# A change to a kernel

A Trainium2 kernel in Tile. Each change is traced through the code before it is run; then its result is given, and at the end why.

## The inputs

From the reference program:

~~~python
D_MODEL = 1024
BATCH = 1
SEQ = 512
DEPTH = 1
CTX_LEN = 256
GRID_W = 64
N_MIXERS = 3
CHUNK = 64
Q_BLOCK = 128
EPS = 1e-6
GDN_HEADS = 8
GDN_DK = D_MODEL // GDN_HEADS
GDN_DV = D_MODEL // GDN_HEADS
GDN_CONV = 5
GDN_IN = 2 * GDN_HEADS * GDN_DK + 2 * GDN_HEADS * GDN_DV + 4 * GDN_HEADS
MLSTM_HEADS = 8
MLSTM_DQK = D_MODEL // (2 * MLSTM_HEADS)
MLSTM_DV = D_MODEL // MLSTM_HEADS
MLSTM_IN = 2 * MLSTM_HEADS * MLSTM_DQK + 2 * MLSTM_HEADS * MLSTM_DV + 4 * MLSTM_HEADS
ATTN_HEADS = 8
ATTN_KV_HEADS = 2
ATTN_GROUP = ATTN_HEADS // ATTN_KV_HEADS
ATTN_DH = D_MODEL // ATTN_HEADS
ATTN_IN = (ATTN_HEADS + 2 * ATTN_KV_HEADS) * ATTN_DH
ROPE_THETA = 10000.0
FFN_DIM = ((8 * D_MODEL // 3 + 127) // 128) * 128
FFN_CONV = 3
F32 = jnp.float32
DEPTH_2 = 2
MEM_LEN = 256
MASK_VALUE = -1e30
TINY = 1e-30
A_HEADS = 8
A_NOPE = 64
A_ROPE = 32
A_V = 64
A_Q_RANK = 384
A_KV_RANK = 256
A_QBLOCK = 128
B_HEADS = 8
B_DK = 128
B_DV = 64
B_CHUNK = 16
C_HEADS = 8
C_KV_HEADS = 2
def setup_inputs(seed=0):
    out = dict(first_inputs(seed))
    for name, value in second_inputs(seed + 1).items():
        if name != "x":
            out[name + "_2"] = value
    return out
def setup_inputs(seed=0):
    import zlib
    import numpy as np
    out = dict(_drawn_inputs(seed))
    spreads = {}
    factors = {'c_ctx': 3.87,
     'norm1_g': 5.922,
     'norm2_g': 5.338,
     'ffn_conv_b': 8.0,
     'gdn_norm_g': 8.0,
     'a_gq_2': 8.0,
     'a_gkv_2': 8.0,
     'b_gout_2': 6.671,
     'c_sink_2': 8.0,
     'g_x_2': 8.0,
     'g_mem_2': 8.0,
     'g_ffn_2': 2.676,
     'g_final_2': 2.821}
    for name, (base, spread) in spreads.items():
        noise = np.random.default_rng([zlib.crc32(name.encode()), seed]).standard_normal(out[name].shape)
        drawn = base * np.exp(spread * noise) if base else spread * noise
        out[name] = jnp.asarray(drawn.astype(out[name].dtype))
    for name, factor in factors.items():
        out[name] = (out[name] * factor).astype(out[name].dtype)
    return out
~~~

## The kernel

This version passes the check below. Parts that the changes do not touch are left out, as marked.

~~~python
import math
from contextlib import ExitStack, contextmanager
import numpy as np
import concourse.bass as bass
import concourse.tile as tile
from concourse import mybir
F32 = mybir.dt.float32
F32R = mybir.dt.float32r
BF16 = mybir.dt.bfloat16
I32 = mybir.dt.int32
AF = mybir.ActivationFunctionType
ALU = mybir.AluOpType
AX = mybir.AxisListType
PSUM = bass.MemoryType.PSUM
DRAM = bass.MemoryType.DRAM
P = 128
D = 1024
S = 512
# ... lines 19 to 21 left out
class Prog:
    WR, WH = 3, 2
    def __init__(self, tc, ctx, ins):
        self.tc = tc
        self.nc = tc.nc
        self.ins = ins
# ... lines 28 to 45 stand in the diff
            else:
                self.sm = pool
            yield pool
            self.sm, self.sp = old
    def t(self, tag, bufs, cols=512, dtype=F32, keep=False, pool=None):
        pool = pool or (self.sp if keep else self.sm)
        return pool.tile([P, cols], dtype, tag=tag, name=self.nm(tag), bufs=bufs)
    def xt(self, dtype=F32R):
        return self.xp.tile([P, 512], dtype, tag="X", name=self.nm("X"), bufs=16)
    def small(self, shape, tag, bufs, dtype=F32, pool=None):
        return (pool or self.sm).tile(shape, dtype, tag=tag, name=self.nm(tag), bufs=bufs)
# ... lines 57 to 72 stand in the diff
        i = self.cnt.get(key, 0)
        self.cnt[key] = i + 1
# ... lines 75 to 87 left out
    def split(self, src, tag, bufs, scale=None, n=512, le="v", keep=False, pool=None):
# ... lines 89 to 99 left out
        raw = self.wp.tile([P, 1024], F32, tag="wraw", name=self.nm("wr"), bufs=self.WR)[:, :src.shape[-1]]
# ... lines 101 to 104 left out
        hi = self.wp.tile([P, 1024], F32R, tag="whi", name=self.nm("wh"), bufs=self.WH)[:, :F]
# ... lines 106 to 109 left out
    def wload(self, name, b, F):
        return self.wload_cols(name, b, 0, F)
    WHI_SEQ = "a"
    WLO_SEQ = "v"
    def mm3(self, ps, w, x, start, stop):
        nc = self.nc
        wh, wl = w
        xh, xl = x
        nc.tensor.matmul(ps, wh, xh, start=start, stop=False)
        nc.tensor.matmul(ps, wh, xl, start=False, stop=False)
        nc.tensor.matmul(ps, wl, xh, start=False, stop=stop)
    def gemm_block(self, ps, w, X, C, c0, kt, n=512, k0=0, first=True, last=True):
# ... lines 122 to 127 left out
    def strip(self, name, b, X, n=512):
        ps = self.ps()[:, :n]
        self.gemm_block(ps, self.wload(name, b, 1024), X, P, 0, 8, n=n)
        return ps
    def rows_gemm(self, name, b0, X, pst):
        nc = self.nc
        for kb in range(4):
            wh, wl = self.wload(name, b0 + kb, 1024)
            for t, ps in enumerate(pst):
                for k in range(2):
                    xh, xl = X[kb * 2 + k]
                    s, f = kb == 0 and k == 0, kb == 3 and k == 1
                    c = slice(k * 512, k * 512 + 512)
                    ts = slice(t * P, t * P + P)
                    nc.tensor.matmul(ps, xh[:, ts], wh[:, c], start=s, stop=False)
                    nc.tensor.matmul(ps, xh[:, ts], wl[:, c], start=False, stop=False)
                    nc.tensor.matmul(ps, xl[:, ts], wh[:, c], start=False, stop=f)
# ... lines 145 to 155 left out
        self.cstt = self.cst.tile([P, self.ins["cst"].shape[1]], F32, tag="cstt", name="cstt")
# ... lines 157 to 168 left out
    def rsqrt(self, src, n, y, m, t, parts=1):
        nc = self.nc
        w = src.shape[-1] // parts
        cols = [tuple(a[:, i * w:i * w + w] for a in (src, y, m, t)) for i in range(parts)]
        for s_, y_, m_, t_ in cols:
            if parts == 1:
                nc.scalar.activation(y_, s_, AF.Ln, scale=1.0 / n, bias=self.eps[:y.shape[0]])
            nc.vector.tensor_scalar(m_, s_, 1.0 / n, EPS, ALU.mult, ALU.add)
            if parts > 1:
                nc.scalar.activation(y_, m_, AF.Ln)
            nc.scalar.activation(y_, y_, AF.Exp, scale=-0.5)
        for s_, y_, m_, t_ in cols:
            nc.vector.scalar_tensor_tensor(t_, y_, -0.5, m_, ALU.mult, ALU.mult)
            nc.vector.tensor_tensor(t_, t_, y_, ALU.mult)
            nc.vector.scalar_tensor_tensor(y_, t_, 1.5, y_, ALU.add, ALU.mult)
        return y
    def rsqrt_small(self, src, n, width):
        y, m, t = (self.sp.tile([P, 16], F32, tag="rq" + c, name=self.nm("rq"), bufs=4)[:, :width] for c in "ymt")
        return self.rsqrt(src, n, y, m, t), m
    def square_add(self, acc, x, last=False, scale=1.0):
        nc = self.nc
        n = x.shape[-1]
        sq = self.t("sq", 3, keep=True)[:, :n]
        nc.scalar.activation(sq, x, AF.Square, scale=scale)
# ... lines 193 to 197 left out
        ps = self.ps("a")[:, :width]
        self.nc.tensor.matmul(ps, self.ones, acc, start=True, stop=True)
# ... lines 200 to 202 left out
        ps = self.ps("a")[:, :ntile]
# ... lines 204 to 210 left out
        nc.scalar.activation(a, a, AF.Ln, bias=self.one)
# ... lines 212 to 214 left out
def blocks(w, cols, C, kt=None):
# ... lines 216 to 233 left out
def rope_tables():
    half = 16
    inv = (np.float32(10000.0) ** (-np.arange(half, dtype=np.float32) / np.float32(half))).astype(np.float32)
# ... lines 237 to 256 left out
def second_constants():
# ... lines 258 to 264 left out
    big = np.stack([cos, sin, ssin, np.concatenate([onehot, mask, np.zeros((95, 512), np.float32)])]).astype(np.float32)
# ... lines 266 to 269 left out
    st = np.ones(512, np.float32)
# ... lines 271 to 285 left out
    order, at = [], {}
    def put(name, cols):
        at[name] = len(order) // 128
# ... lines 289 to 310 left out
def second_arrays(ins):
# ... lines 312 to 318 left out
    order, at = w2cols()
    for l in range(2):
# ... lines 321 to 335 left out
        out[f"w_out{l}"] = blocks(g["w_out"][l], np.arange(1024), 128)
        out[f"x_wq{l}"] = blocks(g["x_wq"][l], np.arange(1024), 128)
        out[f"x_wk{l}"] = blocks(g["x_wkv"][l], np.arange(1024), 128)
        wv = g["x_wkv"][l][:, 1024:]
        out[f"x_wv{l}"] = np.ascontiguousarray(
            wv.reshape(4, 2, 128, 2, 512).transpose(3, 0, 2, 1, 4).reshape(8, 128, 1024))
        out[f"x_wo{l}"] = blocks(g["x_wo"][l], np.arange(1024), 128)
        ff = np.stack([blocks(g["f_w1"][l], np.arange(2816), 128), blocks(g["f_w3"][l], np.arange(2816), 128)], 1)
        out[f"f_w13{l}"] = np.ascontiguousarray(ff.reshape(44, 128, 1024))
        out[f"f_w2{l}"] = blocks(g["f_w2"][l], np.arange(1024), 128)
    return out
def second_vectors(v, ins):
    g = {k[:-2]: np.asarray(a) for k, a in ins.items() if k.endswith("_2")}
    for l in range(2):
        for n in ("g_mix", "a_gq", "a_gkv", "g_x", "g_mem", "g_ffn"):
            v.add(f"{n}{l}", fcols(g[n][l]))
        v.add(f"gout{l}", np.concatenate([g["b_gout"][l]] * 2).reshape(128, 1))
# ... lines 353 to 356 left out
def first_arrays(ins):
# ... lines 358 to 362 left out
    cols = []
    for h in range(8):
        for part in (1, 0, 2):
# ... lines 366 to 394 left out
    same = (i[:, None] // 64) == (i[None, :] // 64)
# ... lines 396 to 411 left out
def mem_norm(p, raw, new, tmp):
    nc = p.nc
    p.mem_rk = p.cst.tile([P, 256], F32, tag="mem_rk", name="mem_rk")
    p.mem_rc = p.cst.tile([P, 2], F32, tag="mem_rc", name="mem_rc")
    S = []
    for k in range(0, 8, 2):
        sq = new()
        nc.scalar.activation(sq, pairs(p, raw(), k), AF.Square)
        S += [sq[:, :256], sq[:, 256:]]
    ps = p.ps()
# ... lines 422 to 429 left out
    p.kd = [[p.dram([P, 512], "kd") for h in range(4)] for l in range(2)]
    p.vd = [[[p.dram([P, 512], "vd") for n in range(2)] for t in range(2)] for l in range(2)]
def mem_split(p, l, raw, new):
    X = []
    for k in range(0, 8, 2):
        r, hi, lo = pairs(p, raw(), k), new(), new()
        for i in range(2):
            c = slice(i * 256, i * 256 + 256)
            g = p.col(f"g_mem{l}")[:, k + i:k + i + 1]
            p.nc.scalar.activation(hi[:, c], r[:, c], AF.Identity, scale=g)
            p.nc.vector.scalar_tensor_tensor(lo[:, c], r[:, c], g, f32(hi[:, c]), MULT, SUB)
            X.append((hi[:, c], lo[:, c]))
    return X
def mem_keys(p, l, X, m, out):
    ps = p.strip(f"x_wk{l}", m, X, n=256)
    p.nc.vector.tensor_tensor(out, ps, p.mem_rk, MULT)
    p.nc.sync.dma_start(p.kd[l][m // 2][:, (m % 2) * 256:(m % 2) * 256 + 256], out)
def mem_values(p, l, X, n, out):
    pst = [p.ps() for _ in range(2)]
    p.rows_gemm(f"x_wv{l}", n * 4, X, pst)
    for t in range(2):
        f = out()
        p.nc.scalar.activation(f, pst[t], AF.Identity, scale=p.mem_rc[:, t:t + 1])
        p.nc.sync.dma_start(p.vd[l][t][n], f)
def window_bias(p, new):
    nc = p.nc
    t5, rel = new(), [new(), new()]
    for dst, src in ((t5, p.ins["big"][3]), (rel[0], p.ins["rel"][0]), (rel[1], p.ins["rel"][1])):
        nc.sync.dma_start(dst, src)
    def rest():
        p.relrow = []
        for h in range(8):
# ... lines 462 to 464 left out
            row = new()
# ... lines 466 to 475 left out
def lower_bounds(p):
    nc = p.nc
    d, pz, na, sp = (p.cst.tile([P, 16], F32, tag=f"lb_{n}", name=f"lb_{n}") for n in ("d", "pz", "na", "sp"))
# ... lines 479 to 482 left out
    nc.scalar.activation(sp, na, AF.Ln, bias=p.one)
# ... lines 484 to 503 left out
    def __init__(self, p, gain, keep=False):
        self.p, self.gain, self.keep = p, gain, keep
        self.acc = None
        self.pre = None
        self.X, self.x, self.xd = [], [], []
# ... lines 509 to 529 left out
        self.last = p.square_add(None, x)
# ... lines 531 to 536 left out
    def done(self, cols=False):
        p = self.p
        p.xd = self.xd
        p.X = self.X
# ... lines 541 to 550 left out
    ps = p.strip(name, b, p.X)
# ... lines 552 to 554 left out
def softmax_rows(p, src, scale, negm, den, width, pool=None):
    pr = p.t("e", 3, 512, pool=pool)[:, :width]
    p.nc.scalar.activation(pr, src, AF.Exp, bias=negm, scale=scale, accum_out=den)
# ... lines 558 to 562 left out
def side_by_side(p, ps, out, scale=None):
# ... lines 564 to 566 left out
    src = ps.rearrange("p (h c) -> p h c", c=64)
# ... lines 568 to 571 left out
        nc.scalar.activation(hi, src, AF.Identity, scale=scale)
# ... lines 573 to 576 left out
    at = G.at
# ... lines 578 to 589 left out
    z, rq = rank(at["cq"], 3, 384, "z")
# ... lines 591 to 599 left out
    ps = p.strip(w_in, at["kr"], p.X)
# ... lines 601 to 606 left out
        R = half[1 - i]
# ... lines 608 to 613 left out
        ps = p.ps()
        ts = slice(t * P, t * P + P)
# ... lines 616 to 636 left out
    for pr in range(4):
# ... lines 638 to 655 left out
        Y = p.t("x", 3, keep=True)
# ... lines 657 to 690 left out
    at = G.at
# ... lines 692 to 710 left out
        O = p.ps("o")
        Y = p.t("x", 3, keep=True)
# ... lines 713 to 767 left out
    at = G.at
    w_in = f"w_in{l}"
    hgrn_consts(p, pools)
    pst = [p.ps("a"), p.ps("a"), p.ps("b"), p.ps("b")]
# ... lines 772 to 793 left out
    mm = nc.tensor.matmul
# ... lines 795 to 805 left out
        nc.scalar.activation(a, a, AF.Ln, bias=p.one)
# ... lines 807 to 826 left out
        nc.scalar.activation(b, b, AF.Exp, scale=-1.0)
# ... lines 828 to 845 left out
        for i, src in enumerate((qd[d], kend[d])):
# ... lines 847 to 881 left out
    bc = lambda a: a.unsqueeze(1).broadcast_to([P, 4, P])
# ... lines 883 to 901 left out
    ps = p.ps("o")
# ... lines 903 to 906 left out
        mm(ps, v, ah, start=jt == 0, stop=False)
        mm(ps, v, al, start=False, stop=jt == 3)
    nc.scalar.copy(O, ps[64:])
    nc.vector.tensor_tensor(O, ps[:64], O, ADD)
def branch(p, l, G, pool, n):
    nc = p.nc
    bi = "abc".index(n)
    Y = [p.split(p.load(d, "yl", 2, pool=pool), "ys", 8, le="g", pool=pool) for d in G.y[n]]
# ... lines 915 to 929 left out
def out_proj(p, name, Y, gain, kt=8, keep=False, cols=False):
    R = Resid(p, gain, keep)
    if p.r1d is not None:
        R.pre = p.col("fnorm"), p.load(p.r1d, "z", 3, keep=True)
        p.r1d = None
    for m in range(8):
        ps = p.ps()
# ... lines 937 to 943 left out
def cross(p, l):
    nc = p.nc
    V = [[p.split(p.load(p.vd[l][t][n], "kvl", 2), "V", 8, le="g") for n in range(2)] for t in range(2)]
    Y = []
# ... lines 948 to 979 left out
def ffn(p, l):
    nc = p.nc
    U = []
    for m in range(22):
# ... lines 984 to 988 left out
        U.append(p.split(z1, "U", 44, le="g"))
    return U
def layer(p, l):
    G = Box()
# ... lines 993 to 1002 stand in the diff
        p.stage = f"br{l}"
# ... lines 1004 to 1006 left out
        with p.pool(f"win{l}"):
            p.stage = f"win{l}"
            window(p, l, G)
        with p.pool(f"M{l}"):
            p.stage = f"br{l}"
            for n in "ac":
                M = branch(p, l, G, br, n)
            p.stage = f"wo{l}"
            out_proj(p, f"w_out{l}", M, p.col(f"g_x{l}"))
    with p.pool(f"cr{l}"):
        p.stage = f"cr{l}"
        Y = cross(p, l)
        p.stage = f"xo{l}"
        out_proj(p, f"x_wo{l}", Y, p.col(f"g_ffn{l}"))
    with p.pool(f"ffn{l}"):
        p.stage = f"ffn{l}"
        U = ffn(p, l)
        p.stage = f"f2{l}"
        if l == 0:
            out_proj(p, f"f_w2{l}", U, p.col("g_mix1"), kt=22, cols=True)
        else:
            R = out_proj(p, f"f_w2{l}", U, None, kt=22, keep=True)
            final(p, R)
def final(p, R):
    nc = p.nc
    p.stage = "fin"
    for k in range(8):
        t = R.x[k]
# ... lines 1035 to 1040 stand in the diff
    def __init__(self, p, row):
        nc = p.nc
# ... lines 1043 to 1047 left out
        for i, (n, row) in enumerate((("c", row), ("c_ctx", rowc))):
            nc.vector.tensor_tensor(sc[:, :, i], p.col(n), p.sigmoid(p.col(n), a[:, 8 * i:8 * i + 8]), MULT)
            for q in range(2):
                ps = p.ps("ab"[i])
                for j in range(4):
                    dg = p.t("dg", 4, P)
                    nc.vector.tensor_scalar(dg, p.ident, sc[:, q * 4 + j, i:i + 1], None, MULT)
                    nc.tensor.matmul(ps[:, j * P:j * P + P], p.ones, dg, start=True, stop=True)
# ... lines 1056 to 1065 stand in the diff
                                                 (dst if o else p.col("b_mod"))[:, j:j + 1], MULT, ADD,
                                                 accum_out=dst[:, j:j + 1])
    def by_tensor(self):
        p, nc = self.p, self.p.nc
        ps = p.ps("o")
        for j in range(7):
            w = p.wraw(p.ins["w_mods"][j])
# ... lines 1073 to 1075 left out
        for i, dst in enumerate((p.modl, p.modc)):
            nc.vector.tensor_tensor(dst[:, 9:16], v[:, :, i], p.col("b_mod")[:, 9:16], ADD)
# ... lines 1078 to 1081 left out
def modulated(p, x, r, a, b, new, tmp, pack=1):
    nc = p.nc
    n = r.shape[-1]
    X = []
# ... lines 1086 to 1112 left out
def gates(p, H, C, gd):
    nc = p.nc
    w = p.wload("gdn_in", 24, 1024)
    pl, pc = p.ps(), p.ps()
# ... lines 1117 to 1123 left out
        src = bcx[:32, t * P:t * P + P] if t < 2 else bl[:32, (t - 2) * P:(t - 2) * P + P]
# ... lines 1125 to 1127 left out
    new = lambda n, s=sh: gd.pool.tile(s, F32, tag="gt" + n, name="gt" + n, bufs=1)
# ... lines 1129 to 1134 left out
    nc.scalar.activation(na, na, AF.Ln, bias=p.one)
# ... lines 1136 to 1141 left out
    nc.scalar.activation(na, na, AF.Ln, bias=p.one)
# ... lines 1143 to 1148 left out
    gd.beta, gd.g = beta, g
    ps = p.ps("a")
# ... lines 1151 to 1158 left out
    gd.e, gd.dl = ex[:, 0], ex[:, 1]
    gd.al = [ex[:, 2], ex[:, 3]]
    gd.rki = new("rki", [P, NT, 8])
    gd.rq = new("rq", [P, 4, 8])
    gd.rb, gd.kd = new("rb"), new("kd")
# ... lines 1164 to 1173 left out
    for src, dst, n in segs:
        nc.scalar.activation(dst, src, AF.Identity, scale=wc(2))
# ... lines 1176 to 1181 left out
    nc.scalar.activation(a, a, AF.Exp, scale=-1.0)
    nc.scalar.activation(a, a, AF.Ln, bias=p.one)
# ... lines 1184 to 1187 left out
def head_prep(p, h, H, C, gd, grp):
# ... lines 1189 to 1196 left out
        pc = p.ps()
# ... lines 1198 to 1200 left out
        sq = p.t("cs", 3, L0 + 512)[:, :n]
# ... lines 1202 to 1209 left out
    ps = p.ps("a")
# ... lines 1211 to 1224 left out
    for d in range(2):
        G = p.t("G", 2, 384)
        nc.gpsimd.tensor_tensor(six(G), gd.g[:, :, d, h:h + 1].broadcast_to([P, NT, 64]),
                                gd.c("gge" if d else "gle").unsqueeze(1).broadcast_to([P, NT, 64]), MULT)
        ps = p.ps("a")[:, :384]
        nc.tensor.matmul(ps, gd.c("lt" if d else "gt"), G, start=True, stop=False)
        nc.tensor.matmul(six(ps), gd.identb, gd.negm[d].unsqueeze(1).broadcast_to([P, NT, 64]), start=False, stop=True)
# ... lines 1232 to 1245 left out
    qk = p.ps("a")
# ... lines 1247 to 1257 left out
    def tiles(ps, o, src, t0, n):
        for t in range(n):
            nc.tensor.transpose(ps[:, o + t * P:o + t * P + P], src[:, tcol(t0 + t):tcol(t0 + t) + P], p.ident)
# ... lines 1261 to 1266 left out
    ps, kt = p.ps("b"), p.t("kv", 3)
# ... lines 1268 to 1270 left out
    ps, vt = p.ps("b"), p.t("kv", 3)
# ... lines 1272 to 1274 left out
    ps, kv = p.ps("b"), p.t("kv", 3)
# ... lines 1276 to 1285 left out
    g.dk, g.dv = p.dram([NT, P, 2, P], "dk"), p.dram([NT, P, 2, P], "dv")
    g.dq, g.dQK = p.dram([P, 2, 512], "dq"), p.dram([P, 2, 4, 2, 64], "dQK")
# ... lines 1288 to 1291 left out
def inverses(p, grp):
# ... lines 1293 to 1296 left out
    sq = lambda a: a.rearrange("p (j i) -> p j i", j=32)
    X, nb = (p.t(f"i{c}", 1, 1024, pool=pool) for c in "xn")
    nc.gpsimd.memset(nb[32:64], 0.0)
    for d in range(2):
        nc.sync.dma_start(X[rows[d]], grp.dN[d].rearrange("h t q j i -> (h t q) (j i)"))
    nc.scalar.mul(nb[rows[0]], X[rows[0]], -1.0)
    nc.scalar.mul(sq(nb)[rows[1]], sq(X)[rows[1]].rearrange("p j i -> p i j"), -1.0)
    nc.gpsimd.memset(X[:n], 0.0)
    nc.gpsimd.memset(X[:n, ::33], 1.0)
    nv, xv = sq(nb)[:n], sq(X)[:n]
    for k in range(31, 0, -1):
        t = p.t("it", 1, 384, pool=pool)[:n, :k * (32 - k)].rearrange("p (j c) -> p j c", j=k)
# ... lines 1309 to 1315 stand in the diff
    nc.scalar.copy(sq(tr)[rows[1]], sq(X)[rows[1]].rearrange("p j i -> p i j"))
    for d in range(2):
        R_, T_ = (X, tr) if d == 0 else (tr, X)
        nc.sync.dma_start(grp.dR[d][0].rearrange("h t q j i -> (h t q) (j i)"), R_[rows[d]])
        nc.sync.dma_start(grp.dR[d][1].rearrange("h t q j i -> (h t q) (j i)"), T_[rows[d]])
        first = 0 if d == 0 else 1
        for h in range(2):
            nc.gpsimd.memset(grp.R[d][h], 0.0)
            for q in range(4):
                qs = slice(q * 32, q * 32 + 32)
# ... lines 1326 to 1338 stand in the diff
    for d in range(2):
        for c in range(2):
            rb, ra = c * 64 + (d == 1) * 32, c * 64 + (d == 0) * 32
# ... lines 1342 to 1348 stand in the diff
    h0 = grp.i * 2
    v3 = lambda a: a.rearrange("p (h c) -> p h c", h=2)
    hc = lambda h: slice(h * P, h * P + P)
# ... lines 1352 to 1365 stand in the diff
        for h in range(2):
# ... lines 1367 to 1373 stand in the diff
            nc.scalar.copy(s.wq[:, :, c, half(c)], pw[:, :, c])
        if t >= 2:
# ... lines 1376 to 1390 stand in the diff
                mm(ps[half(c), hc(h)], s.wq[:, h, c, half(c)], S0[:, hc(h)], start=True, stop=True)
            else:
                mm(ps[:, hc(h)], s.wq[:, h, c], S0[:, hc(h)], start=True, stop=True)
# ... lines 1394 to 1415 stand in the diff
            else:
                for h in range(2):
                    nc.scalar.activation(Sa[:, hc(h)], S0[:, hc(h)], AF.Identity,
                                         scale=gd.al[c][:, s.t, s.d, h0 + h:h0 + h + 1])
            nc.vector.tensor_tensor(S1, Sa, ps, ADD)
        S[s.d] = S1
# ... lines 1422 to 1433 stand in the diff
            nc.vector.tensor_tensor(s.tmp, s.tmp, ps[:, :256], ADD)
            nc.gpsimd.tensor_tensor(o, o, s.tmp, ADD)
            finish(s.t - 2, o)
    def finish(t, o):
        bc = lambda a: a.unsqueeze(2).broadcast_to([P, 2, P])
        nc.gpsimd.tensor_tensor(v3(o), v3(o), bc(gd.rq[:, t, h0:h0 + 2]), MULT)
        ss = p.small([P, 2], "oss", 2, pool=pool)
        sq = new("osq", 1)
        for h in range(2):
# ... lines 1443 to 1450 stand in the diff
        gd.od[t, grp.i] = d
    nxt = [prepare(0, d) for d in range(2)]
    for step in range(NT):
        cur = nxt
        if step + 1 < NT:
            nxt = [prepare(step + 1, d) for d in range(2)]
        for i in range(2):
# ... lines 1458 to 1466 stand in the diff
    c1 = gd.pool.tile([P, n], F32, tag="c1", name="c1")
    nc.sync.dma_start(c1, p.ins["cst1"])
    gd.c = lambda name: c1[:, p.cst1_off[name][0]:sum(p.cst1_off[name])]
    gd.identb = gd.pool.tile([P, P], BF16, tag="identb", name="identb")
    nc.vector.tensor_copy(gd.identb, p.ident)
    gd.hsel, gd.negm = [], []
    for c in range(2):
# ... lines 1474 to 1476 left out
        gd.hsel.append(t)
    for m in ("negf", "negb"):
        t = gd.pool.tile([P, 64], BF16, tag=m, name=m)
        nc.vector.tensor_copy(t, gd.c(m))
        gd.negm.append(t)
def others(p, gd, H, mod, newc, z, pool):
    nc = p.nc
    todo = []
    Z = Box()
    def gate(m):
        t = z("z")
        nc.scalar.copy(t, p.strip("gdn_gate", m, H))
        a = p.sigmoid(t, z("z2"))
        nc.gpsimd.tensor_tensor(t, t, a, MULT)
# ... lines 1491 to 1508 stand in the diff
    for l in range(2):
        todo.append((0, lambda l=l: split(l)))
        for m in range(8):
            todo.append((2.6, lambda l=l, m=m: keys(l, m)))
        for n in range(2):
            todo.append((10.2, lambda l=l, n=n: values(l, n)))
    todo.append((0, lambda: lower_bounds(p)))
    return todo
def gdn(p):
    nc = p.nc
    gd = Box()
    gd.od, gd.gate = {}, []
# ... lines 1521 to 1527 stand in the diff
            xc = []
            for k in range(4):
                t = p.t("xc", 4)
                nc.sync.dma_start(t.rearrange("p (k n) -> p k n", k=2),
                                  p.ins["ctxT"][2 * k:2 * k + 2].rearrange("k p n -> p k n"))
                xc += [t[:, :256], t[:, 256:]]
            mod.by_tensor()
            for j in range(9):
                mod.column(j, 1024)
            p.stage = "h"
            mh = lambda: p.t("mh", 4)
            rl = norm_rows(p, xl)
            rc = norm_rows(p, xc)
            H = modulated(p, xl, rl, scales(p, p.col("norm1_g"), p.modl, 0), p.modl[:, 0:8], p.xt, mh)
# ... lines 1542 to 1553 stand in the diff
                    p.stage = f"prep{h}"
# ... lines 1555 to 1562 stand in the diff
                    while todo and spent < upto:
                        cost, f = todo.pop(0)
                        stage, p.stage = p.stage, "fill"
                        f()
                        p.stage = stage
# ... lines 1568 to 1597 stand in the diff
    x, acc = [], None
    p.xd = []
    g = scales(p, p.col("norm2_g"), p.modl, 24)
    for m in range(8):
        t = new()
        nc.sync.dma_start(t, p.ins["xT"][m])
        ps = p.strip("gdn_out", m, Y)
        nc.vector.scalar_tensor_tensor(t, ps, p.modl[:, 16 + m:17 + m], t, MULT, ADD)
        x.append(t)
        s = sq()
        nc.scalar.activation(s, t, AF.Square)
        d = p.dram([P, 512], "xd")
        nc.sync.dma_start(d, t)
        p.xd.append(d)
        if m == 7:
            nc.vector.tensor_scalar(t, t, g[:, m:m + 1], None, MULT)
            break
        nc.scalar.activation(t, t, AF.Identity, scale=g[:, m:m + 1])
        if acc is not None:
            nc.gpsimd.tensor_tensor(s, acc, s, ADD)
        acc = s
    ps = p.ps("a")
    nc.tensor.matmul(ps, p.ones, acc, start=True, stop=False)
    nc.tensor.matmul(ps, p.ones, s, start=False, stop=True)
    fill()
    r = p.rsqrt(ps, D, new(), new(), new(), 2)
    return modulated(p, x, r, None, p.modl[:, 24:32], p.xt, tmp)
def conv_glu(p, X):
    nc = p.nc
    xdo = p.xd
    with p.pool("glu"):
        p.stage = "glu"
        U = []
        for m in range(22):
# ... lines 1632 to 1635 left out
            nc.scalar.activation(t, pg, AF.Identity, scale=wc(1), bias=p.col("fconvb")[:, m:m + 1])
            nc.vector.scalar_tensor_tensor(t[:, 1:], pg[:, :511], wc(0), t[:, 1:], MULT, ADD)
            nc.vector.scalar_tensor_tensor(t[:, :511], pg[:, 1:], wc(2), t[:, :511], MULT, ADD)
# ... lines 1639 to 1642 left out
        p.stage = "gl2"
# ... lines 1644 to 1647 left out
        p.xd, p.X = [], []
# ... lines 1649 to 1662 left out
        p.stage = "fin1"
        p.r, p.rc, p.r1d = rstd_twice(p, a1, a2)
def rstd_twice(p, a1, a2):
    nc = p.nc
    ps1, ps2, pc = p.ps(), p.ps(), p.ps("o")
# ... lines 1668 to 1672 left out
    def both(s1, s2, new):
# ... lines 1674 to 1680 left out
    r1, r = both(ps1, ps2, lambda c: p.t("z", 3, keep=True) if c == "v" else
# ... lines 1682 to 1684 left out
    rc = both(pc[:, :4], pc[:, 4:8], lambda c: p.sp.tile([P, 16], F32, tag="rq" + c, name=p.nm("rq"), bufs=4)[:, :4])[1]
    return r, rc, d
def body(tc, names, aps, out, offs):
    with ExitStack() as ctx:
        p = Prog(tc, ctx, dict(zip(names, aps)))
# ... lines 1690 to 1697 stand in the diff
            for l in range(2):
                layer(p, l)
def arrays_of(inputs):
    ins = {k: np.asarray(v) for k, v in inputs.items()}
    v = Pack()
    first_vectors(v, ins)
    second_vectors(v, ins)
    c, c1 = constants(), first_constants()
    c2, big = second_constants()
    tr = lambda a: np.ascontiguousarray(a[0].T).reshape(8, 128, -1)
    arrays = {"xT": tr(ins["x"]), "ctxT": tr(ins["ctx"]), "memT": tr(ins["mem_2"]), "vec": v.array(),
# ... lines 1709 to 1725 left out
~~~

## The check

Each version is built for the chip and then run in the instruction-level simulator with its race detector on. The run must end, and the outputs must be finite and agree with the reference within bounds. A version can fail by a data race, a semaphore race, a deadlock, NaN or inf, wrong values, a read of memory that it has not written, or a refusal by the build. The simulator fills memory that was never written with NaN and refuses most reads of bytes that still belong to an earlier tile. Tile gives a tile its slot at its first write; tiles of one tag take their slots in the order in which the code first writes them, while other ready work may be reordered; a deadlock over slots is found when the kernel is built.

## Change 1, to the kernel above

~~~diff
--- before.py
+++ after.py
@@ -28,18 +28,21 @@
         self.n = 0
         self.stage = "S"
         self.cnt = {}
-        self.cst = ctx.enter_context(tc.tile_pool(name="cst", bufs=1))
-        self.wp = ctx.enter_context(tc.tile_pool(name="wp", bufs=2))
+        self.cst = ctx.enter_context(self.tiles("cst"))
+        self.wp = ctx.enter_context(self.tiles("wp"))
         self.dr = ctx.enter_context(tc.tile_pool(name="dr", bufs=1, space=DRAM))
-        self.xp = ctx.enter_context(tc.tile_pool(name="xp", bufs=1))
+        self.xp = ctx.enter_context(self.tiles("xp"))
         self.sm = self.sp = None
         self.kc = {}
+        self.psb = {}
     def nm(self, s):
         self.n += 1
         return f"{self.stage}_{s}_{self.n}"
+    def tiles(self, name, **kw):
+        return self.tc.tile_pool(name=name, bufs=1, reuse_waits="tile", **kw)
     @contextmanager
-    def pool(self, name, keep=False):
-        with self.tc.tile_pool(name=name, bufs=1) as pool:
+    def pool(self, name, keep=False, **kw):
+        with self.tiles(name, **kw) as pool:
             old = self.sm, self.sp
             if keep:
                 self.sp = pool
@@ -57,16 +60,18 @@
     @contextmanager
     def banks(self, **bufs):
         with ExitStack() as st:
-            self.psb = {t: (st.enter_context(self.tc.tile_pool(name="ps" + t, bufs=1, space=PSUM)), n)
-                        for t, n in bufs.items()}
+            old = self.psb
+            self.psb = {**old, **{t: (st.enter_context(self.tiles("ps" + t, space=PSUM)), n)
+                                  for t, n in bufs.items()}}
             yield
+            self.psb = old
     def ps(self, tag="g"):
         pool, n = self.psb[tag]
         return pool.tile([P, 512], F32, tag=tag, name=self.nm("ps" + tag), bufs=n)
     def dram(self, shape, tag):
         return self.dr.tile(shape, F32, name=self.nm(tag))
-    def load(self, src, tag, bufs, cols=512, keep=False, pool=None):
-        t = self.t(tag, bufs, cols, keep=keep, pool=pool)
+    def load(self, src, tag, bufs, cols=512, keep=False, pool=None, n=None):
+        t = self.t(tag, bufs, cols, keep=keep, pool=pool)[:, :n]
         self.nc.sync.dma_start(t, src)
         return t
     def pick(self, key, seq):
@@ -993,10 +998,10 @@
     G.at = w2cols()[1]
     G.y = {"a": [], "b": [], "c": []}
     G.acc = [None] * 8
-    with p.pool(f"he{l}") as even, p.pool(f"hg{l}") as odd, p.tc.tile_pool(name=f"ht{l}", bufs=1) as tail:
+    with p.pool(f"he{l}") as even, p.pool(f"hg{l}") as odd, p.tiles(f"ht{l}") as tail:
         p.stage = f"hg{l}"
         hgrn(p, l, G, (even, odd), tail)
-    with p.pool(f"ml{l}") as low, p.pool(f"mm{l}") as mid, p.pool(f"mla{l}"), p.tc.tile_pool(name=f"me{l}", bufs=1) as high:
+    with p.pool(f"ml{l}") as low, p.pool(f"mm{l}") as mid, p.pool(f"mla{l}"), p.tiles(f"me{l}") as high:
         p.stage = f"mla{l}"
         mla(p, l, G, low, mid, high)
     with p.pool(f"br{l}") as br, p.pool(f"acc{l}") as G.pool:
@@ -1035,6 +1040,7 @@
         (nc.gpsimd if k % 3 == 2 else nc.vector).tensor_tensor(t, t, p.r, MULT)
         nc.sync.dma_start(p.out[k * P:(k + 1) * P, :], t)
 MULT, ADD, SUB, MAX, MIN = ALU.mult, ALU.add, ALU.subtract, ALU.max, ALU.min
+GS, MORE, RB, F0, F1 = [[0], [1], [2, 3]], 2, 8, 20, 5.6
 NT = 6
 L0 = 258
 class Modulation:
@@ -1056,10 +1062,10 @@
                 nc.scalar.copy(row[:, q * 512:q * 512 + 512], ps)
         p.modl = p.cst.tile([P, 48], F32, tag="modl", name="modl")
         p.modc = p.cst.tile([P, 16], F32, tag="modc", name="modc")
-    def column(self, j, n, pool=None):
+    def column(self, j, n, pool=None, tag="wm", bufs=4):
         p = self.p
         for o in range(0, 1024, n):
-            t = p.load(p.ins["w_mod"][j][:, o:o + n], "wm", 4 if j < 16 else 2, n, pool=pool)
+            t = p.load(p.ins["w_mod"][j][:, o:o + n], tag, bufs, n, pool=pool)
             for i, dst in enumerate((p.modl, p.modc) if j < 16 else (p.modl,)):
                 out = t if i == 1 or j >= 16 else p.t("wmj", 1, n)
                 p.nc.vector.tensor_tensor_reduce(out, t, self.rows[i][:, o:o + n], 1.0,
@@ -1309,7 +1315,7 @@
         nc.gpsimd.tensor_tensor(t, nv[:, :k, k:k + 1].broadcast_to([n, k, 32 - k]),
                                 xv[:, k:k + 1, k:].broadcast_to([n, k, 32 - k]), MULT)
         nc.gpsimd.tensor_tensor(xv[:, :k, k:], xv[:, :k, k:], t, ADD)
-    grp.R = [[pool.tile([P, NT * P], F32, tag="R", name=p.nm("R"), bufs=12).rearrange("p (t i) -> p t i", t=NT) for h in range(2)] for d in range(2)]
+    grp.R = [[pool.tile([P, NT * P], F32, tag="R", name=p.nm("R"), bufs=RB).rearrange("p (t i) -> p t i", t=NT) for h in range(2)] for d in range(2)]
     TB = pool.tile([P, 2, NT, 32], F32, tag="TB", name=p.nm("TB"), bufs=1)
     tr = nb
     nc.scalar.copy(sq(tr)[rows[0]], sq(X)[rows[0]].rearrange("p j i -> p i j"))
@@ -1326,13 +1332,14 @@
                 nc.sync.dma_start(grp.R[d][h][qs, :, qs], grp.dR[d][0][h, :, q].rearrange("t j i -> j t i"))
                 if q % 2 == first:
                     nc.sync.dma_start(TB[qs, h], grp.dR[d][1][h, :, q].rearrange("t j i -> j t i"))
-    px, pr = p.ps("a"), p.ps("b")
+    px = p.ps("i")
     x = p.t("it", 1, 384, pool=pool)
     each = [(d, h, t, c, c * 64 + (d == 1) * 32, c * 64 + (d == 0) * 32, (h * NT + t) * 32)
             for d in range(2) for h in range(2) for t in range(NT) for c in range(2)]
     for d, h, t, c, rb, ra, o in each:
         nc.tensor.matmul(px[ra:ra + 32, o:o + 32], grp.NB[rb:rb + 32, h, t], TB[rb:rb + 32, h, t], start=True, stop=True)
     nc.scalar.copy(x, px[:, :384])
+    pr = p.ps("i")
     for d, h, t, c, rb, ra, o in each:
         nc.tensor.matmul(pr[rb:rb + 32, o:o + 32], x[ra:ra + 32, o:o + 32], grp.R[d][h][ra:ra + 32, t, ra:ra + 32],
                          start=True, stop=True)
@@ -1342,7 +1349,7 @@
             for h in range(2):
                 nc.scalar.mul(grp.R[d][h][rb:rb + 32, :, ra:ra + 32],
                               pr[rb:rb + 32, h * 192:h * 192 + 192].rearrange("p (t i) -> p t i", t=NT), -1.0)
-def scan(p, grp, gd, pool, fill):
+def scan(p, grp, gd, pool, banks, more):
     nc = p.nc
     mm = nc.tensor.matmul
     new = lambda tag, bufs, cols=256: p.t(tag, bufs, cols, pool=pool)
@@ -1352,14 +1359,16 @@
     half = lambda c: slice(c * 64, c * 64 + 64)
     O, done = {}, {}
     S = [None, None]
+    if grp.i == 3:
+        wide = p.t("ix", 1, 1024, pool=grp.pool)
     def prepare(step, d):
         s = Box()
         s.d, s.step = d, step
         s.t = t = step if d == 0 else (1 - step if step < 2 else 7 - step)
         s.bc = lambda a: a[:, t, d, h0:h0 + 2].unsqueeze(2).broadcast_to([P, 2, P])
-        k4 = p.load(grp.dk[t].rearrange("p h c -> p (h c)"), "k4", 3, 256, pool=pool)
-        v4 = p.load(grp.dv[t].rearrange("p h c -> p (h c)"), "v4", 3, 256, pool=pool)
-        ke, s.kd = new("ke", 2), new("kd", 4)
+        k4 = p.load(grp.dk[t].rearrange("p h c -> p (h c)"), "k4", 3 + (more > 0), 256, pool=pool)
+        v4 = p.load(grp.dv[t].rearrange("p h c -> p (h c)"), "v4", 3 + (more > 0), 256, pool=pool)
+        ke, s.kd = new("ke", 2), new("kd", 4 + more)
         nc.gpsimd.tensor_tensor(v3(ke), v3(k4), s.bc(gd.e), MULT)
         nc.gpsimd.tensor_tensor(v3(s.kd), v3(k4), s.bc(gd.kd), MULT)
         ps = p.ps()
@@ -1367,7 +1376,7 @@
             R = grp.R[d][h][:, t]
             mm(ps[:, hc(h)], R, v4[:, hc(h)], start=True, stop=True)
             mm(ps[:, 256 + h * P:384 + h * P], ke[:, hc(h)], R, start=True, stop=True)
-        s.u, s.wq = new("u", 4), new("wq", 4, 512).rearrange("p (h c i) -> p h c i", h=2, c=2)
+        s.u, s.wq = new("u", 4 + more), new("wq", 4 + more, 512).rearrange("p (h c i) -> p h c i", h=2, c=2)
         nc.scalar.copy(s.u, ps[:, :256])
         pw = ps[:, 256:].rearrange("p (h c i) -> p h c i", h=2, c=2)
         for c in range(2):
@@ -1376,15 +1385,15 @@
             for c in range(2):
                 o = (t - 2) * P + c * 64
                 nc.sync.dma_start(s.wq[:, :, c, half(1 - c)], grp.dq[:, :, o:o + 64])
-            s.qk = p.load(grp.dQK[:, d, t - 2].rearrange("p h i -> p (h i)"), "sQK", 4, 128, pool=pool)
+            s.qk = p.load(grp.dQK[:, d, t - 2].rearrange("p h i -> p (h i)"), "sQK", 4 + more, 128, pool=pool)
         return s
     def first(s, c):
         S0 = S[s.d]
-        s.y = new("y", 4) if c == (0 if s.d == 0 else 1) else s.y
+        s.y = new("y", 4 + more) if c == (0 if s.d == 0 else 1) else s.y
         if S0 is None:
             nc.vector.tensor_copy(s.y[half(c)], s.u[half(c)])
             return
-        s.pc = p.ps("cd"[s.d])
+        s.pc = p.ps(banks[s.d])
         ps = s.pc[:, :256]
         for h in range(2):
             if s.t < 2:
@@ -1394,22 +1403,22 @@
         nc.vector.tensor_tensor(s.y[half(c)], s.u[half(c)], ps[half(c)], SUB)
         if s.t >= 2:
             if c == (0 if s.d == 0 else 1):
-                s.tmp = new("tmp", 4)
+                s.tmp = new("tmp", 4 + more)
             nc.vector.tensor_tensor(v3(s.tmp)[half(c)], v3(ps[half(1 - c)]), s.bc(gd.e)[half(c)], MULT)
     def second(s, c):
         S0 = S[s.d]
         if s.step == NT - 1 and c == (1 if s.d == 0 else 0):
             return
         if S0 is None:
-            s.pc = p.ps("cd"[s.d])
+            s.pc = p.ps(banks[s.d])
         ps = s.pc[:, 256:]
         for h in range(2):
             mm(ps[:, hc(h)], s.kd[half(c), hc(h)], s.y[half(c), hc(h)], start=True, stop=True)
-        S1 = new(f"S{s.d}", 2)
+        S1 = new(f"S{s.d}{grp.i % 2}", 2)
         if S0 is None:
             nc.scalar.copy(S1, ps)
         else:
-            Sa = new("Sa", 2)
+            Sa = new("Sa", 2 + more // 2)
             if grp.i >= 2:
                 a = gd.al[c][:, s.t, s.d, h0:h0 + 2]
                 nc.gpsimd.tensor_tensor(v3(Sa), v3(S0), a.unsqueeze(2).broadcast_to([P, 2, P]), MULT)
@@ -1422,12 +1431,12 @@
     def output(s):
         if s.t < 2:
             return
-        ps = p.ps("g" if grp.i == 3 and s.step == NT - 1 else "o")
+        ps = p.ps("g" if grp.i >= 2 and s.step == NT - 1 else "o")
         for h in range(2):
             for c in range(2):
                 mm(ps[half(c), hc(h)], s.qk[half(c), h * 64:h * 64 + 64], s.y[half(c), hc(h)], start=True, stop=True)
         if s.t not in O:
-            O[s.t] = new("O", 5)
+            O[s.t] = wide[:, (s.t - 2) * 256:(s.t - 1) * 256] if grp.i == 3 else new("O", 5)
             nc.vector.tensor_tensor(O[s.t], s.tmp, ps[:, :256], ADD)
         else:
             o = O[s.t]
@@ -1443,8 +1452,8 @@
             nc.scalar.activation(sq[:, hc(h)], o[:, hc(h)], AF.Square, accum_out=ss[:, h:h + 1])
         r, _ = p.rsqrt_small(ss, P, 2)
         nc.gpsimd.tensor_tensor(v3(o), v3(o), bc(r), MULT)
-        if grp.i == 3:
-            gd.od[t, 3] = o
+        if grp.i >= 2:
+            gd.od[t, grp.i] = o
             return
         d = p.dram([P, 256], "od")
         nc.sync.dma_start(d, o)
@@ -1458,9 +1467,10 @@
             for f in (first, second):
                 for s in cur:
                     f(s, i if s.d == 0 else 1 - i)
+                yield
         for s in cur:
             output(s)
-        fill(step)
+        yield
 def gdn_consts(p, gd):
     nc = p.nc
     n = p.ins["cst1"].shape[1]
@@ -1491,18 +1501,18 @@
         d = p.dram([P, 512], "gate")
         nc.sync.dma_start(d, t)
         gd.gate.append(d)
-        mod.column(16 + m, 512, pool)
+        mod.column(16 + m, 512, pool, "C", 8)
     def norm():
         mem_norm(p, newc, lambda: p.xt(F32), lambda n: z("z2")[:, :n])
     def split(l):
         Z.X = mem_split(p, l, newc, p.xt)
     def keys(l, m):
         mem_keys(p, l, Z.X, m, z("z")[:, :256])
-        mod.column(24 + l * 12 + m, 512, pool)
+        mod.column(24 + l * 12 + m, 512, pool, "C", 8)
     def values(l, n):
         mem_values(p, l, Z.X, n, lambda: z("z"))
         for j in range(2):
-            mod.column(32 + l * 12 + n * 2 + j, 512, pool)
+            mod.column(32 + l * 12 + n * 2 + j, 512, pool, "C", 8)
     for m in range(8):
         todo.append((5.1, lambda m=m: gate(m)))
     todo.append((5, norm))
@@ -1521,7 +1531,7 @@
     with p.pool("GA", keep=True) as ga, p.tc.tile_pool(name="C", bufs=1) as cp:
         gd.pool = ga
         newc = lambda dtype=F32: cp.tile([P, 512], dtype, tag="C", name=p.nm("C"), bufs=8)
-        with p.pool("stk", keep=True), p.pool("st"), p.banks(g=3, a=2, b=2, o=1):
+        with p.pool("stk", keep=True), p.pool("st"), p.banks(a=2, b=2, o=1):
             p.stage = "mod"
             mod = Modulation(p, ga.tile([P, 1024], F32, tag="rowl", name="rowl"))
             xl = [p.load(p.ins["xT"][k], "xl", 8) for k in range(8)]
@@ -1542,12 +1552,12 @@
             C = modulated(p, xc, rc, scales(p, p.col("norm1_g"), p.modc, 0), p.modc[:, 0:8], lambda: newc(F32R), mh,
                           pack=2)
             gdn_consts(p, gd)
-        with p.tc.tile_pool(name="iv", bufs=1) as iv:
+        with p.tc.tile_pool(name="iv", bufs=1) as iv, p.banks(i=1):
             grps = [new_group(p, gi, iv) for gi in range(4)]
             def inv(g):
                 p.stage = f"inv{g}"
                 inverses(p, grps[g])
-            with p.pool("prep"), p.banks(g=3, a=3, b=2):
+            with p.pool("prep"), p.banks(a=2, b=2):
                 p.stage = "gat"
                 gates(p, H, C, gd)
                 for h in range(8):
@@ -1555,8 +1565,8 @@
                     head_prep(p, h, H, C, gd, grps[h // 2])
                     if h in (3, 5):
                         inv(h // 2 - 1)
-            with p.pool("scan") as sp, p.banks(g=3, o=1, c=1, d=1, a=1, b=1):
-                todo = others(p, gd, H, mod, newc, lambda n: p.t(n, 2, pool=iv), sp)
+            with p.pool("scan") as sp, p.banks(o=1, c=1, d=1, a=1):
+                todo = others(p, gd, H, mod, newc, lambda n: p.t(n, 2, pool=iv), cp)
                 spent = 0
                 def fill(upto):
                     nonlocal spent
@@ -1568,30 +1578,40 @@
                         spent += cost
                 def heads_out(gi):
                     o = [gd.od[t, gi] for t in range(4)]
-                    if gi < 3:
-                        o = [p.load(d, "ol", 4, 256, pool=sp) for d in o]
+                    if gi < 2:
+                        o = [newc()[:, :256] for d in o]
+                        for t, d in zip(o, [gd.od[t, gi] for t in range(4)]):
+                            nc.sync.dma_start(t, d)
                     for h in range(2):
                         g = p.load(gd.gate[gi * 2 + h], "z", 2, pool=iv)
-                        ps = p.ps("ab"[h])
+                        ps = p.ps()
                         for t in range(4):
                             nc.tensor.transpose(ps[:, t * P:t * P + P], o[t][:, h * P:h * P + P], p.ident)
                         nc.vector.scalar_tensor_tensor(g, ps, p.col("gnorm"), g, MULT, MULT)
                         Y.append(p.split(g, "X", 16, pool=p.xp))
                 Y = []
-                fill(20)
-                for g in range(4):
-                    p.stage = f"scan{g}"
-                    scan(p, grps[g], gd, sp, lambda step: fill(20 + (g * NT + step + 1) * 5.6))
-                    if g < 2:
-                        inv(g + 2)
-                    if g == 2:
-                        todo += [(1.7, lambda i=i: heads_out(i)) for i in range(3)]
+                fill(F0)
+                steps = 0
+                for gs in GS:
+                    run = [scan(p, grps[g], gd, sp, ("cd", "ai")[i], MORE) for i, g in enumerate(gs)]
+                    for part in range(NT * 5):
+                        for g, f in zip(gs, run):
+                            p.stage = f"scan{g}"
+                            next(f)
+                        if part % 5 == 4:
+                            steps += len(gs)
+                            fill(F0 + steps * F1)
+                    for g in gs:
+                        if g < 2:
+                            inv(g + 2)
+                            todo.append((1.7, lambda g=g: heads_out(g)))
                 fill(1000)
                 p.stage = "gout"
                 bias = window_bias(p, newc)
+                heads_out(2)
                 heads_out(3)
-                new = lambda: iv.tile([P, NT * P], F32, tag="R", name=p.nm("R"), bufs=12)[:, :512]
-                return gdn_out(p, Y, new, lambda: p.t("z2", 2, pool=iv), lambda: p.t("wq", 4, pool=sp), bias)
+                new = lambda: iv.tile([P, NT * P], F32, tag="R", name=p.nm("R"), bufs=RB)[:, :512]
+                return gdn_out(p, Y, new, lambda: p.t("z2", 2, pool=iv), lambda: p.t("wq", 4 + MORE, pool=sp), bias)
 def gdn_out(p, Y, new, sq, tmp, fill):
     nc = p.nc
     p.stage = "gout"
@@ -1690,8 +1710,9 @@
         p.out = out
         p.vec_off, p.cst_off, p.cst1_off, p.cst2_off = offs
         p.load_consts()
+        ctx.enter_context(p.banks(g=3))
         H = gdn(p)
-        with p.pool("P2", keep=True), p.banks(o=1, a=2, b=2, g=3):
+        with p.pool("P2", keep=True), p.banks(o=1, a=2, b=2):
             p.stage = "set"
             layer_consts(p)
             conv_glu(p, H)
~~~

### Trace

**Step 1. The hunks in order.**
- `Prog.__init__`, `tiles`, `pool`: SBUF pools now go through `reuse_waits="tile"`.
- `banks`: PSUM pools nest, `psb` merges the outer dictionary and is restored on exit; `load` gains a column count `n`.
- `layer`: tail and high pools use `tiles`.
- Constants: `GS, MORE, RB, F0, F1 = [[0], [1], [2, 3]], 2, 8, 20, 5.6`.
- `column`: tag and bufs are parameters.
- `inverses`: tag `R` goes from 12 to `RB` slots; `px` and `pr` use bank tag `i`.
- `scan`: becomes a generator; per-tag bufs grow by `more`; chain banks come from an argument; state tags split by group parity; group 3's O lives in `wide` (tag `ix`); groups 2 and 3 keep results in SBUF.
- `others`: column loads use tag `C` in `cp`.
- `gdn`: new bank layout, interleaved groups 2 and 3, `heads_out` on `newc` and `g` banks, `new` for `gdn_out` with `bufs=RB`.
- `body`: `g=3` opened once.

**Step 2. PSUM count.** The Trainium skill gives 8 banks per partition. Setup: g3 + a2 + b2 + o1 = 8. Preparation: g3 + i1 + a2 + b2 = 8. Scan: g3 + i1 + o1 + c1 + d1 + a1 = 8. Second part: g3 + o1 + a2 + b2 = 8. No printed user of tag `b` remains inside the scan block: `heads_out` calls `p.ps()` and `inverses` uses `i`. The layout fits exactly.

**Step 3. `i` bank with one slot in `inverses`.** Does `pr` collide with `px`? `pr = p.ps("i")` now stands after `nc.scalar.copy(x, px[:, :384])`. The first matmul into `pr` reads `x`, so it follows the copy, which is the last read of `px`. The slot frees before it is needed.

**Step 4. Generator trips.** Per step there are two values of `i`, each with two `yield`s, and one after `output`: 5. Six steps give 30, and `range(NT * 5)` makes 30 `next` calls. The first call runs `prepare(0)` and `prepare(1)` and stops after the first `first`; the 30th stops at the last yield, after `output` of step 5. No `StopIteration`, and no output is skipped.

**Step 5. Two interleaved groups against 6 `kd`, `u`, `wq` slots.** Write order at step 0: group 2 step 0 (two tiles), group 2 step 1 (two), group 3 step 0 (two), group 3 step 1 (two). That is 8 tiles for 6 slots. Do tiles 7 and 8 wait on something that waits on them? They need slots that are released, for example by group 2 step 0 when it finishes. That step needs its own tiles 1 and 2, banks `c` and `d`, and tags `y`, `Sa`, `S00`, `S10`. `Sa` is shared in order with group 3 step 0, whose tiles 5 and 6 have slots. Neither requires group 3 step 1, and other ready work may proceed while tile 7 waits. Only two current tiles per group, four in total, are indispensable; the same holds in the middle trip and at the last, which prepares nothing.

Tag `g`: a blocked step-1 preparation may hold slots there, but the chain asks for `g` only in the last `output`, after all preparations. No cycle arises.

**Step 6. `wide`.** Is it the memory of `inverses`' `X`? The tag `ix` with 1024 columns matches `p.t(f"i{c}", 1, 1024, pool=pool)` for c = x. The last `X` is that of `inv(3)`, called after scan 1, so its DMA reads precede scan 3's first write in code order. Slices `(t - 2) * 256` to `(t - 1) * 256` for t = 2..5 cover 0..1024. Where `grp.pool` is assigned is left out. Group 2's four O tiles fit the 5 slots of tag `O`, and stay until `heads_out(2)`.

**Step 7. `R` during the inversions.** Each group takes 4 tiles. `inv(0)` and `inv(1)` fill 8. `inv(2)` follows scan 0, which releases 4; `inv(3)` follows scan 1. Scans 2 and 3 then use all 8 together. Eight slots suffice for the scans.

**Step 8. `R` in `gdn_out`.** The lambda is `iv.tile([P, NT * P], F32, tag="R", name=p.nm("R"), bufs=RB)[:, :512]`, passed as `new`. Are 8 slots enough there?

The loop `for m in range(8)` does `t = new()` and `x.append(t)`. Trip m = 0 writes tile 1 by `nc.sync.dma_start(t, p.ins["xT"][m])`; it is rewritten in place by `scalar_tensor_tensor`, squared, stored to `xd`, then scaled in place by `nc.scalar.activation(t, t, AF.Identity, scale=...)`. Trip m = 3 does the same with tile 4. Trip m = 7 writes tile 8, scales it by `tensor_scalar` and breaks. Once the scans' `R` tiles are released, the eight x tiles occupy all eight slots.

Next comes `r = p.rsqrt(ps, D, new(), new(), new(), 2)`: tiles 9, 10 and 11 of tag `R`. With `parts=2`, `rsqrt` first writes `m_` by `nc.vector.tensor_scalar(m_, s_, 1.0 / n, EPS, ...)`, then `y_` by `Ln`, then `t_`. The first of these needs a ninth slot.

**Step 9. Can any x tile be released first?** The only later user printed is `modulated(p, x, r, None, p.modl[:, 24:32], p.xt, tmp)`. It takes the scaled x together with `r`, and `r` is the `y` that `rsqrt` returns. The body of `modulated` is partly left out, but the norm scaled by `r` cannot be formed before `r` exists, and the in-place scaled values have no other reader. So each x tile stays live until `r` is complete, while `r`'s scratch waits for an x tile's slot. The old count of 12 covered 8 + 3 = 11; 8 does not. Squares use `z2` and `modulated`'s scratch uses `wq`, so neither offers a slot of tag `R`. The cycle holds on every schedule.

**Step 10. Remaining places.** Scan pool growth: k4 1, v4 1, kd 2, u 2, wq 4, sQK 1, y 2, tmp 2, Sa 1, S 4 = 20 KiB. Removed: four `R` slots 12 KiB, `wm` 4 KiB, `ol` 4 KiB = 20 KiB. The sum balances, so lack of space is not indicated. `column` loads into `C` have 512 columns, the width of that tag, and are read at once. `heads_out(0)` and `heads_out(1)` copy from DRAM tiles stored by `finish`. What `reuse_waits="tile"` does is not printed.

**Step 11. Weighing.** The interleaved scan and its banks close. The fault is the count in tag `R`: eleven tiles needed at once in `gdn_out`, eight slots. It does not depend on timing and would be met while the kernel is built. The forecast is a deadlock over slots, between `rsqrt`'s scratch and the x tiles that `modulated` still has to read.

Verdict before the run: it deadlocks (chance of passing: 5 in 100).

### Result

The version deadlocked.

~~~text
DeadlockException: Deadlock detected!
Tile glu_wh_2040_9019 (needed by I-9021, InstActivation from kernel.py::84) is waiting for a slot of tag 'whi' of pool 'wp' (bufs=2); all of that tag's slots are held by glu_wh_2028_8941, glu_wh_2032_8972.
Tile glu_wr_2055_9126 (needed by I-9127, InstDMACopy from kernel.py::106) is waiting for a slot of tag 'wraw' of pool 'wp' (bufs=3); all of that tag's slots are held by glu_wr_2039_9017, glu_wr_2043_9048, glu_wr_2051_9095.
Tile gout_R_1996_8844 (needed by I-8846, InstTensorScalarPtr from kernel.py::181) is waiting for a slot of tag 'R' of pool 'iv' (bufs=8); all of that tag's slots are held by gout_R_1914_8474, gout_R_1921_8513, gout_R_1928_8553, gout_R_1935_8593, gout_R_1942_8633, gout_R_1949_8673, gout_R_1956_8713, gout_R_1963_8753.
If the tiles on a line above must be live at the same time, raise bufs= for their tag or give some of them another tag.
  line 1743, in kernel: with _tile.TileContext(nc, schedule_with_timeline_sim=True) as tc:
~~~

## Trying a fix

Step 8 found this fault. `gout_R_1996_8844`, needed by I-8846, `InstTensorScalarPtr`, is the first `rsqrt` scratch; `gout_R_1914_8474` to `gout_R_1963_8753` are the eight x tiles in pool `iv`. The `glu_wh` and `glu_wr` lines are likely later work queued behind it.

~~~diff
--- before.py
+++ after.py
@@ -1641,5 +1641,5 @@
     nc.tensor.matmul(ps, p.ones, s, start=False, stop=True)
     fill()
-    r = p.rsqrt(ps, D, new(), new(), new(), 2)
+    r = p.rsqrt(ps, D, tmp(), tmp(), tmp(), 2)
     return modulated(p, x, r, None, p.modl[:, 24:32], p.xt, tmp)
 def conv_glu(p, X):
~~~

Tag `R` then holds only the eight x tiles. The three scratch tiles take `wq` slots, of which there are six and which the scans have finished with. Only `r` outlives `rsqrt`, so five remain for `modulated`, which managed with four before. Widths match at 512 columns, and no pool grows. The remaining risk is a second fault in the interleaved scan or in `reuse_waits="tile"`, which the build-time deadlock would have hidden. Chance of passing: 85 in 100.

The patched version passed the check.

The run confirms that the build and the check pass with `tmp()` for the scratch; the patched version was not run on a chip. The patch cures the fault, since tag `R` now carries eight tiles for eight slots. It gives up one of the six `wq` slots while `r` is live, so `modulated` has five for its scratch. Raising `RB` to 11 would be another way to supply the slots, for 9 KiB more per partition in pool `iv`; it was not run, and whether that space is free is not shown.

## Why change 1 failed

Tiles that are live at the same time need that many slots in their tag, and the message itself gives this rule. In `gdn_out` no x tile can be released before `r` exists, and `r` is the result of the `rsqrt` that waits for a slot. The passing kernel had the same call, protected by `bufs=12`. With the scratch in another tag the cycle is removed and not merely hidden.

On a chip. The build stops while the instructions are being ordered, so no program exists and nothing reaches a chip.

The trace in hindsight. The forecast was right, and steps 8 and 9 decided it. Step 9 leaned on a `modulated` partly left out, and the listed holders support it. Step 6 left open where `grp.pool` is assigned, and step 10 left `reuse_waits="tile"` open. The failing build bears on the slots in steps 5 and 7: its message lists only x tiles as holders of tag `R` and no waiting tile of the scans, so the ordering had gone past the inversions and scans. It ran nothing, so it says nothing of their values or races. The pass of the patched version, which keeps the bank layout, the interleaved scan and `RB` at 8, agrees with them, though it tested none of those hunks alone.

To carry over. When a change lowers the slot count of a tag, count the live tiles in every user of that tag, scratch included, and ask whether a holder can be released before the waiting tile's result exists.
